# A change to a kernel

A Trainium2 kernel in raw Bass. Each change is traced through the code before it is run; then its result is given, and at the end why.

## The inputs

From the reference program:

~~~python
D_MODEL = 1024
BATCH = 1
SEQ = 256
DEPTH = 1
MEM_LEN = 256
MLA_NOPE = 128
MLA_ROPE = 64
MLA_V = 128
MLA_HEADS = D_MODEL // MLA_V
MLA_KV_RANK = 256
GLA_HEADS = 4
GLA_DK = D_MODEL // 2 // GLA_HEADS
GLA_DV = D_MODEL // GLA_HEADS
GLA_GATE_RANK = 16
GLA_GATE_NORMALIZER = 16.0
GLA_CHUNK = 64
MEM_HEADS = 4
MEM_DQK = 64
MEM_DV = D_MODEL // MEM_HEADS
N_BRANCHES = 3
D_FF = 4 * D_MODEL
ATTN_BLOCK = 128
ROPE_THETA = 10000.0
EPS = 1e-6
IN_SPLITS = (
    MLA_HEADS * (MLA_NOPE + MLA_ROPE),
    MLA_KV_RANK,
    MLA_ROPE,
    GLA_HEADS * GLA_DK,
    GLA_HEADS * GLA_DK,
    GLA_HEADS * GLA_DV,
    GLA_GATE_RANK,
    GLA_HEADS * GLA_DV,
    MEM_HEADS * MEM_DQK,
    N_BRANCHES * D_MODEL,
)
D_IN = sum(IN_SPLITS)
GRID_W = 64
CTX_LEN = 256
HEAD_DIM = 64
A_HEADS = 8
A_KV_HEADS = 2
A_GROUPS = A_HEADS // A_KV_HEADS
B_HEADS = 8
B_KV_HEADS = 2
B_GROUPS = B_HEADS // B_KV_HEADS
WINDOW = 128
BLOCK = 128
D_FF_2 = 2816
CONV_WIDTH = 3
LN_EPS = 1e-5
N_MOD = 6
def setup_inputs(seed=0):
    out = dict(first_inputs(seed))
    for name, value in second_inputs(seed + 1).items():
        if name != "x":
            out[name + "_2"] = value
    return out
def setup_inputs(seed=0):
    import zlib
    import numpy as np
    out = dict(_drawn_inputs(seed))
    spreads = {}
    factors = {'g_mix': 4.041,
     'b_gate': 8.0,
     'g_ckv': 8.0,
     'g_q_nope': 8.0,
     'g_k_nope': 8.0,
     'g_q_rope': 8.0,
     'g_k_rope': 8.0,
     'b_gla_gate': 8.0,
     'g_gla_out': 8.0,
     'g_mem': 8.0,
     'g_q_mem': 8.0,
     'g_k_mem': 8.0,
     'g_ffn': 3.334,
     'ctx_2': 8.0,
     'c_ctx_2': 6.141,
     'b_mod_2': 5.738,
     'b_in_2': 8.0,
     'attn_sink_2': 8.0,
     'q_norm_g_2': 8.0,
     'k_norm_g_2': 8.0,
     'w_branch_b_2': 2.958,
     'ln1_b_2': 2.876,
     'conv_b_2': 8.0,
     'ln2_b_2': 2.85}
    for name, (base, spread) in spreads.items():
        noise = np.random.default_rng([zlib.crc32(name.encode()), seed]).standard_normal(out[name].shape)
        drawn = base * np.exp(spread * noise) if base else spread * noise
        out[name] = jnp.asarray(drawn.astype(out[name].dtype))
    for name, factor in factors.items():
        out[name] = (out[name] * factor).astype(out[name].dtype)
    return out
~~~

## The kernel

This version passes the check below. Parts that the changes do not touch are left out, as marked.

~~~python
from contextlib import ExitStack
import numpy as np
import concourse.bass as bass
import concourse.mybir as mybir
F32 = mybir.dt.float32
F32R = mybir.dt.float32r
I32 = mybir.dt.int32
I8 = mybir.dt.int8
ALU = mybir.AluOpType
ACT = mybir.ActivationFunctionType
AX = mybir.AxisListType
P = 128
D = 1024
SEQ = 256
T = SEQ // P
KT = D // P
# ... lines 17 to 36 left out
COLS = 512
# ... lines 38 to 41 left out
    def done(self, ins):
        self.n += 1
        ins.then_inc(self.sem, 1)
        self.eng.wait_ge(self.sem, self.n if self.i is None else self.n + self.per * self.i)
# ... lines 46 to 51 left out
def panels():
    out = [(f"MK{c}", KT, 1) for c in range(3)]
    out += [("AQ", KT, 2)]
    out += [(n, KT, 1) for n in ("CK", "GQ", "GK", "V0", "V1", "R0", "R1", "Q0", "Q1", "Q2", "G20", "G21")]
    out += [(f"UKV{c}", KV_RANK // P, 1) for c in range(4)]
    out += [(f"G{b}{c}", KT, 1) for b in (1, 0) for c in range(2)]
    out += [("WO0", KT, 1), ("WO1", KT, 1), ("CX", KT, 2)]
    out += [(f"WU{c}", KT, 1) for c in range(D_FF // COLS)]
    out += [("WD0", D_FF // P, 1), ("WD1", D_FF // P, 1)]
    out += [(f"IN{c}", KT, 1) for c in range(7)]
    out += [("BA0", KT // 2, 1), ("BA1", KT // 2, 1), ("BB0", KT // 2, 1), ("BB1", KT // 2, 1)]
    out += [("OUT0", KT, 1), ("OUT1", KT, 1)]
    out += [(f"UP{c}", KT, 2) for c in range(FF2 // (COLS // 2))]
# ... lines 65 to 70 left out
        loads = [0] * RING
        for i, (name, kts, per_unit) in enumerate(panels()):
            self.no[name], self.unit[name] = i, len(self.landed)
            for u in range(len(self.landed), len(self.landed) + kts // UNIT):
                loads[u % RING] += 16 * per_unit
                self.landed.append(loads[u % RING])
                self.cols.append(NARROW.get(name, COLS))
        self.units = len(self.landed)
    def bank(self, name):
        return self.no[name] % 2, self.no[name] // 2
PLAN = Plan()
def uses(names, banks=2):
    return {n: (i % banks, i // banks) for i, n in enumerate(names)}
AB_KEYS, AB_QUERIES, AB_OUT = 12, 13, 18
AB_GATE = 2
MOD_CTX = 4
MOD_LOOP = 3
MOD_UNIT = 3
MOD_DOWN = (2, 8, 17, 21, 26)
MOD_TURN = (9, 14, 22, 27)
AB_STEPS = 2 * HEADS * T
AB_FILL = ["IN4", "IN5", "IN6", "BA0", "BA1"]
AB_LAST = 2
def ab_units(i):
    n, steps = (3 * KT + 2 * KT // 2) // UNIT - AB_LAST, AB_STEPS - 1
    return min(n, (2 * n * i + 3 * steps) // (2 * steps)) if i > 0 else 0
def ab_done(units):
    return next(i for i in range(AB_STEPS) if ab_units(i + 1) >= units)
IN_DONE, BA_DONE = [ab_done(4 * c) for c in (1, 2, 3)], ab_done(14)
def t_names():
    g = lambda n, k: [f"{n}.{i}" for i in range(k)]
    mod = lambda first, n: [f"{v}.{c}" for c in range(first, first + n) for v in ("mod", "modt")]
# ... lines 103 to 112 left out
    out += g("oab", 4)[2:] + g("ym", 4) + g("gate2", 2) + g("x3", 4)
# ... lines 114 to 124 left out
T_USE = uses(t_names())
# ... lines 126 to 128 left out
LT_ORDER = ["me", "h", "y", "hc", "h2", "x2", "oab", "ym", "x3"]
def hybrid_kernel(nc, a, out):
    ctx = ExitStack()
    with ctx:
        def sem(name):
            return ctx.enter_context(nc.semaphore(name))
        def sb(name, shape, dt=F32, scope=ctx):
            return scope.enter_context(nc.sbuf_tensor(name, shape, dt))
        acc = [ctx.enter_context(nc.psum_tensor(f"acc{i}", [P, T, COLS], F32)) for i in range(2)]
        tb = [ctx.enter_context(nc.psum_tensor(f"turned{i}", [P, COLS], F32)) for i in range(2)]
# ... lines 139 to 142 left out
        x = sb("x_res", [P, T, D])
        lta = [sb(f"lta_{n}", [P, KT, SEQ], F32R) for n in ("hi", "lo")]
        ident = sb("ident", [P, P])
        keep_past = sb("keep_past", [P, P])
        keep_next = sb("keep_next", [P, P])
        vcol = sb("vcol", [P, 96])
        ccol = sb("ccol", [P, 4, 2 * FT2])
        modc = sb("modc", [P, 48])
        modx = sb("modx", [P, 16])
        ln1c = sb("ln1c", [P, 16])
        x3c = sb("x3c", [P, 16])
        one_col = sb("one_col", [P, 1])
        sic = sb("sic", [P, 16])
        rot = sb("rot", [P, 2, T, 64])
        bias = sb("bias", [P, 2, COLS])
        wm = sb("wm", [P, KT // UNIT, UNIT, COLS])
        modrow = sb("modrow", [2, COLS])
        turn = sb("turn", [P, 2, COLS])
        prob = sb("prob", [P, 2, COLS])
        probT = sb("probT", [P, 2, COLS])
        work = sb("work", [P, T, D])
        stat = sb("stat", [P, 8, 16])
        soft = sb("soft", [P, 4, 10])
        gains = sb("gains", [P, 6 * 64 + DV_GLA + HEADS])
        ROWS, at = {}, 0
        for name, n in (("g_mem", 8), ("g_mix", 8), ("g_ffn", 8), ("g_ckv", 2), ("c_2", 8), ("c_ctx_2", 8),
                        ("g_q_nope", 1), ("g_k_nope", 1), ("b_gla_gate", 4), ("b_mod_2", 48)):
            ROWS[name] = (at, n)
            at += n
        assert at == 96
        def col(name, k=0, n=1):
            return vcol[:, ROWS[name][0] + k:ROWS[name][0] + k + n]
        GAIN, at = {}, 0
# ... lines 176 to 222 left out
        ltb = [sb(f"ltb_{n}", [P, KT, SEQ], F32R) for n in ("hi", "lo")]
# ... lines 224 to 229 left out
        diag = sb("diag", [P, KT, P])
# ... lines 231 to 233 left out
        qkv = sb("qkv", [P, T, 1536], F32, three)
# ... lines 235 to 239 left out
        ym = work
        three.close()
        four = ExitStack()
        lnrow = sb("lnrow", [P, 2, D], F32, four)
# ... lines 244 to 252 left out
        t_full = [sem(f"turned_full{i}") for i in range(2)]
        t_free = [sem(f"turned_free{i}") for i in range(2)]
# ... lines 255 to 258 left out
        mod_landed = [sem(f"mod_landed{i}") for i in range(KT // UNIT)]
# ... lines 260 to 273 left out
        def rope(eng, done, y1, y2, x1, x2, cos, sin, tmp):
# ... lines 275 to 279 left out
            done(eng.tensor_tensor(y2, y2, tmp, ALU.add))
# ... lines 281 to 343 left out
        def _(sp):
            for t in range(T):
                sp.dma_start(memx[:, t], a["mem"][t * P:(t + 1) * P, :]).then_inc(ev(f"mem{t}_landed"), 16)
            def bias_load(name):
                n = n_gate[name]
                sp.wait_ge(bias_used, n + 1)
                if name == "CX":
                    for j, first in enumerate((512, 1280)):
                        sp.dma_start(bias[:, n % 2, 256 * j:256 * j + 256],
# ... lines 353 to 357 left out
                sp.dma_start(bias[:, n % 2], src.partition_broadcast(P)).then_inc(bias_landed[n % 2], 16)
            def panel(name):
                for k in range(units_of(name)):
# ... lines 361 to 363 left out
                    sp.wait_ge(split_ready, u + 1)
                    if name.startswith("DN"):
                        for kk in range(UNIT):
                            r = (UNIT * k + kk) * P
                            sp.dma_start(raw[:, u % RING, kk], a["w_down_2"][r:r + P, COLS * int(name[2]):][:, 0:COLS])\
                              .then_inc(landed[u % RING], 16)
                        continue
                    for first, src in loads_of(name, k):
                        sp.dma_start(raw[:, u % RING, :, first:first + src.shape[2]], src)\
                          .then_inc(landed[u % RING], 16)
            for name in PLAN.no:
                if name.startswith("WU"):
                    if name == "WU0":
                        u0 = PLAN.unit[name]
                        with sp.Fori(0, D_FF // COLS) as c:
                            for k in range(KT // UNIT):
                                sp.wait_ge(split_ready, u0 + k + 1 + 4 * c)
                                sp.dma_start(raw[:, (u0 + k) % RING],
                                             rows(a["w_up"], k)[:, :, bass.ds(COLS * c, COLS)])\
                                  .then_inc(landed[(u0 + k) % RING], 16)
                elif name.startswith("UP"):
                    if name == "UP0":
                        u0 = PLAN.unit[name]
                        with sp.Fori(0, FF2 // 256) as c:
                            for k in range(KT // UNIT):
                                sp.wait_ge(split_ready, u0 + k + 1 + 4 * c)
                                for e in range(2):
                                    sp.dma_start(raw[:, (u0 + k) % RING, :, 256 * e:256 * e + 256],
# ... lines 392 to 395 left out
                if name == "MK0":
                    sp.dma_start(x[:], a["x"].rearrange("(t p) d -> p t d", p=P)).then_inc(ev("x_landed"), 16)
                    for row, (first, n) in list(ROWS.items())[1:]:
                        sp.dma_start(vrow[0][first:first + n, :], a[row].rearrange("(r c) -> r c", c=P))\
                          .then_inc(ev("rows_landed"), 16)
                if name == "MK1":
                    for k, src in enumerate((a["conv_w_2"][0], a["conv_w_2"][1], a["conv_w_2"][2], a["conv_b_2"])):
                        sp.dma_start(vrow[1 + k // 2][44 * (k % 2):44 * (k % 2) + 44, :],
                                     src.rearrange("(r c) -> r c", c=P)).then_inc(ev("conv_rows_landed"), 16)
                    for k, vec in enumerate(("ln1_g_2", "ln1_b_2")):
                        sp.dma_start(vrow[1][4 * FT2 + 8 * k:4 * FT2 + 8 * k + 8, :], a[vec].rearrange("(r c) -> r c", c=P))\
                            .then_inc(ev("conv_rows_landed"), 16)
                    sp.dma_start(stat[:, 7, 4:6].bitcast(I32), a["positions"].rearrange("(t p) -> p t", p=P),
                                  allow_slow_non_contiguous=True).then_inc(ev("pos_landed"), 16)
                if name == "G00":
                    b, k = T_USE["qr.1"]
                    sp.wait_ge(t_full[b], k + 1)
                    sp.dma_start(ar(8192, T, D), a["ctx_2"].rearrange("(t p) d -> p t d", p=P))\
                      .then_inc(ev("ctx_landed"), 16)
                if name == "OUT1":
                    b, k = T_USE["ym.3"]
                    sp.wait_ge(t_full[b], k + 1)
                    for i, v in enumerate(("ln1_g_2", "ln1_b_2")):
                        sp.dma_start(lnrow[:, i], a[v].partition_broadcast(P)).then_inc(ev("ln1_landed"), 16)
                if name == "UP10":
                    sp.wait_ge(ev("x3_residual"), 1)
                    for i, v in enumerate(("ln2_g_2", "ln2_b_2")):
                        sp.dma_start(lnrow[:, i], a[v].partition_broadcast(P)).then_inc(ev("ln2_landed"), 16)
            for t in range(T):
                sp.wait_ge(ev("y_ready"), t + 1)
                sp.dma_start(out[t * P:(t + 1) * P, :], x[:, t, :]).then_inc(stored, 16)
            sp.wait_ge(stored, 16 * T)
        @block.gpsimd
        def _(pool):
            order = Order(pool, pool_order)
            order.done(pool.memset(ident[:], 0.0))
            pool.affine_select(out=ident[:], in_=ident[:], compare_op=ALU.not_equal, fill=1.0, base=0,
                               pattern=[[-1, P]], channel_multiplier=1).then_inc(ev("ident_ready"), 1)
# ... lines 434 to 467 left out
            def mod_loads(first, n):
                with pool.Fori(first, first + n) as c:
                    for k in range(KT // UNIT):
                        pool.wait_ge(mod_free, 4 * c + k + 1)
                        pool.dma_start(wm[:, k], rows(a["w_mod_2"], k)[:, :, bass.ds(COLS * c, COLS)])\
# ... lines 473 to 499 left out
            b, k = T_USE["x2.0"]
            pool.wait_ge(t_full[b], k + 1)
# ... lines 502 to 515 left out
            b, k = T_USE["qA.1"]
            pool.wait_ge(t_full[b], k + 1)
# ... lines 518 to 522 left out
            b, k = T_USE["x3.3"]
            pool.wait_ge(t_full[b], k + 1)
            order.done(pool.tensor_tensor(x[:], x[:], lnrow[:, 0].unsqueeze(1).broadcast_to([P, T, D]), ALU.mult))
            pool.tensor_tensor(x[:], x[:], lnrow[:, 1].unsqueeze(1).broadcast_to([P, T, D]), ALU.add)\
# ... lines 527 to 546 left out
        def _(pe):
            pe.sem_inc(unit_used, RING)
            def unit(name, k, lhs, n=COLS, first_kt=None, i=None, per=0):
# ... lines 550 to 556 left out
                for t in range(T):
                    for kk in range(UNIT):
                        tok = slice(t * P, (t + 1) * P)
                        pairs = [(1, whi), (0, whi), (0, wlo)]
                        for j, (part, w) in enumerate(pairs):
                            ins = pe.matmul(acc[s][:, t, 0:n], lhs[part][:, kt0 + kk, tok], w[:, u % RING, kk, 0:n],
                                            start=(k == 0 and kk == 0 and j == 0),
                                            stop=(last and kk == UNIT - 1 and j == 2))
# ... lines 565 to 570 left out
            def t_begin(name):
                b, k = T_USE[name]
                pe.wait_ge(t_free[b], k + 1)
                return tb[b], t_full[b]
            def turn_tokens(name, src, kts=KT, ready=None, per=2, groups=None):
                for g in groups or range(kts // 2):
# ... lines 577 to 579 left out
                    for kk in range(2):
                        for t in range(T):
                            c = P * (2 * g + kk)
                            ins = pe.transpose(bank[:, 256 * kk + P * t:256 * kk + P * t + P],
                                               src[:, t, c:c + P], ident[:])
# ... lines 585 to 589 left out
            def attend(name, n, scores, blocks, values, fill_a=None, fill_b=None, after=None):
# ... lines 591 to 594 left out
                for i in range(n + 1):
                    if i + 1 < n:
                        score(i + 1)
                    if i < n:
# ... lines 599 to 603 left out
                        for j in range(blocks):
                            ins = pe.transpose(bank[:, P * j:P * j + P],
                                               prob[:, (STEPS[name][0] + i) % 2, P * j:P * j + P], ident[:])
# ... lines 607 to 609 left out
                    if i >= 1:
                        b, k = T_USE[f"{name}.PT{i - 1}"]
                        pe.wait_ge(t_free[b], k + 2)
                        bank, full = t_begin(f"{name}.O{i - 1}")
                        values(i - 1, bank, probT[:, (STEPS[name][0] + i - 1) % 2, :]).then_inc(full, 1)
                    if after:
                        after(i)
            def mod_panel(c):
                bank, full = t_begin(f"mod.{c}")
                if c == 0:
                    pe.wait_ge(ev("sic_ready"), 1)
                pe.wait_ge(mod_free, 4 * c + 4)
                for k in range(KT // UNIT):
                    pe.wait_ge(mod_landed[k], 16 * (c + 1))
                    for kk in range(UNIT):
                        kt = UNIT * k + kk
                        ins = pe.matmul(bank[0:2, :], sic[:, kt:kt + KT + 1:KT], wm[:, k, kk],
                                        start=(kt == 0), stop=(kt == KT - 1))
                    ins.then_inc(mod_free if kt < KT - 1 else full, 1)
            def mod_turn(c):
                b, k = T_USE[f"mod.{c}"]
                pe.wait_ge(t_free[b], k + 2)
                bank, full = t_begin(f"modt.{c}")
                for j in range(4):
                    ins = pe.transpose(bank[:, 2 * j:2 * j + 2], modrow[:, P * j:P * j + P], ident[0:2, 0:2])
                ins.then_inc(full, 1)
            def lt_wait(name, g=3):
                pe.wait_ge(lt_ready, lt_done(name, g))
            def vectors(g, src, n):
                bank, full = t_begin(f"vec.{g}")
                pe.transpose(bank[:, 0:n], src[0:n, :], ident[0:n, 0:n]).then_inc(full, 1)
            pe.wait_ge(ev("ident_ready"), 1)
            pe.wait_ge(ev("g_mem_landed"), 16)
            vectors(0, vrow[0], ROWS["g_mem"][1])
            for t in range(T):
                pe.wait_ge(ev(f"mem{t}_landed"), 16)
            turn_tokens("me", memx)
            panel("MK0", ltb, 256, new="me")
            pe.wait_ge(ev("rows_landed"), 16 * (len(ROWS) - 1))
            vectors(1, vrow[0], 96)
            panel("MK1", ltb)
# ... lines 651 to 664 left out
            for t in range(T):
                ins = pe.transpose(bank[:, P * t:P * t + P], aq[:, t, 0:P], ident[:])
            ins.then_inc(full, 1)
            panel("GQ", lta)
            b, k = T_USE["aT"]
            pe.wait_ge(t_free[b], k + 2)
# ... lines 671 to 685 left out
            for name in ("mqT", "mkT"):
                b, k = T_USE[name]
                pe.wait_ge(t_free[b], k + 2)
# ... lines 689 to 694 left out
            def mem_values(h, bank, pT):
                for t in range(T):
                    for kt in range(T):
                        ins = pe.matmul(bank[:, 256 * t:256 * t + 256], pT[:, 256 * t + P * kt:256 * t + P * kt + P],
                                        kvm[:, kt, 256 + 256 * h:512 + 256 * h], start=(kt == 0), stop=(kt == T - 1))
# ... lines 700 to 708 left out
            for g in ("gqT.0", "gqT.1", "gkT.0", "gkT.1"):
                b, k = T_USE[g]
                pe.wait_ge(t_free[b], k + 2)
# ... lines 712 to 755 left out
            for g in range(4):
                bank, full = t_begin(f"qn.{g}")
                for j in range(2):
                    for t in range(T):
                        c = 192 * (2 * g + j)
                        ins = pe.transpose(bank[:, 256 * j + P * t:256 * j + P * t + P], q[:, t, c:c + P], ident[:])
# ... lines 762 to 764 left out
            for g in range(2):
                bank, full = t_begin(f"qr.{g}")
                for j in range(2):
                    for t in range(T):
                        ins = pe.transpose(bank[:, 256 * j + P * t:256 * j + P * t + P],
                                           work[:, t, 0:512][:, P * (2 * g + j):P * (2 * g + j) + P], ident[:])
                ins.then_inc(full, 1)
            bank, full = t_begin("kp")
            for t in range(T):
                ins = pe.transpose(bank[:, P * t:P * t + P], kpe[:, t, :], ident[:])
            ins.then_inc(full, 1)
            pe.wait_ge(ev("k_normed"), 1)
            for g in range(4):
                bank, full = t_begin(f"kn.{g}")
                for j in range(2):
                    for t in range(T):
                        c = 256 * (2 * g + j)
                        ins = pe.transpose(bank[:, 256 * j + P * t:256 * j + P * t + P], kv[:, t, c:c + P], ident[:])
                ins.then_inc(full, 1)
            for g in ("kn.2", "kn.3"):
                b, k = T_USE[g]
                pe.wait_ge(t_free[b], k + 2)
# ... lines 787 to 794 left out
            def mla_values(h, bank, pT):
                for t in range(T):
                    for kt in range(t + 1):
                        ins = pe.matmul(bank[:, P * t:P * t + P], pT[:, P * (t + kt):P * (t + kt) + P],
                                        kv[:, kt, 256 * h + P:256 * h + 2 * P], start=(kt == 0), stop=(kt == t))
# ... lines 800 to 819 left out
            def up_turn(c, i=None):
                pe.wait_ge(up_done, c + 1 + (2 * i if i is not None else 0))
                for g in range(2):
                    b, k = T_USE[f"WU{c}.{g}"]
                    pe.wait_ge(t_free[b], k + 1 + (2 * i if i is not None else 0))
                    for kk in range(2):
                        for t in range(T):
                            ins = pe.transpose(tb[b][:, 256 * kk + P * t:256 * kk + P * t + P],
                                               up[c % 2][:, t, P * (2 * g + kk):P * (2 * g + kk) + P], ident[:])
                    ins.then_inc(t_full[b], 1)
# ... lines 830 to 849 left out
            for c in range(2):
                for k in range(D_FF // P // UNIT):
# ... lines 852 to 863 left out
                    if c == 0 and k % 2 == 0:
                        for g in range(2):
                            b, n = T_USE[f"WU{k // 2}.{g}"]
                            pe.wait_ge(t_free[b], n + 2)
# ... lines 868 to 877 left out
            def turn_keys(br):
                name = ("kA", "kB")[br]
                pe.wait_ge(ev(f"{name}_normed"), 1)
                for g in range(KVH):
                    bank, full = t_begin(f"{name}.{g}")
                    for j in range(2):
                        for t in range(T):
                            ins = pe.transpose(bank[:, 256 * j + P * t:256 * j + P * t + P],
                                               kdup[:, j, t, P * g:P * g + P], ident[:])
                    ins.then_inc(full, 1)
            def turn_queries(br):
                name = ("qA", "qB")[br]
                pe.wait_ge(ev(f"{name}_normed"), 1)
                for g in range(2):
                    bank, full = t_begin(f"{name}.{g}")
                    for j in range(2):
                        for t in range(T):
                            c = P * (2 * g + j)
                            ins = pe.transpose(bank[:, 256 * j + P * t:256 * j + P * t + P],
                                               work[:, t, c:c + P], ident[:])
                    ins.then_inc(full, 1)
            def turned(*names):
                for g in names:
                    b, k = T_USE[g]
                    pe.wait_ge(t_free[b], k + 2)
# ... lines 903 to 912 left out
            def ab_values(i, bank, pT):
                br, h, t = ab_step(i)
                for kt in range(4):
                    v = qkv[:, kt, 768 * br + 640:768 * br + 768] if kt < 2 else \
                        kvx[:, kt - 2, 256 * br + 128:256 * br + 256]
                    ins = pe.matmul(bank[:, 0:HD], pT[:, P * kt:P * kt + P], v[:, HD * (h // GROUP):][:, 0:HD],
                                    start=(kt == 0), stop=(kt == 3))
# ... lines 920 to 930 left out
            def turn_out(first, last):
                for g in range(first, last):
                    bank, full = t_begin(f"oab.{g}")
                    for kk in range(2):
                        for t in range(T):
                            c = P * (2 * g + kk)
                            ins = pe.transpose(bank[:, 256 * kk + P * t:256 * kk + P * t + P], oab[:, t, c:c + P], ident[:])
# ... lines 938 to 964 left out
            for name in ("BB0", "BB1"):
                for k in range(2):
                    if name == "BB1" and k == 1:
                        turn_tokens("ym", ym, ready="ym_ready", per=1, groups=(0, 1))
                    unit(name, k, ltb, first_kt=4 + 2 * k)
            for k in range(4):
                if k == 2:
                    turn_tokens("ym", ym, ready="ym_ready", per=1, groups=(2, 3))
                lt_wait("ym", k)
                unit("OUT0", k, lta)
            panel("OUT1", lta)
            gate_rows("gate2")
            turn_tokens("x3", x, ready="x3_ready")
            def conv_turn(c, i=None):
                s, k = PLAN.bank(f"UP{c}")
                pe.wait_ge(panel_out[s], k + 2 + (i if i is not None else 0))
                for g in range(2):
                    b, k = T_USE[f"UP{c}.{g}"]
                    pe.wait_ge(t_free[b], k + 1 + (2 * i if i is not None else 0))
                    for kk in range(2):
                        for t in range(T):
                            ins = pe.transpose(tb[b][:, 256 * kk + P * t:256 * kk + P * t + P],
                                               upv[c % 2][:, t, P * (2 * g + kk):P * (2 * g + kk) + P], ident[:])
                    ins.then_inc(t_full[b], 1)
# ... lines 989 to 1005 left out
        def _(act):
# ... lines 1007 to 1026 left out
            def lt_act(name, lt, groups=range(4), before=None):
                for g in groups:
                    if before:
                        before(g)
                    b, k = T_USE[f"{name}.{g}"]
                    act.wait_ge(t_free[b], k + 2)
# ... lines 1033 to 1037 left out
            def t_out(name, dst, n=COLS, scale=1.0, parts=None):
                b, k = T_USE[name]
                act.wait_ge(t_full[b], k + 1)
                act.activation(dst, tb[b][0:(parts or P), 0:n], ACT.Copy, scale=scale).then_inc(t_free[b], 1)
            def attend(name, n, exps, at_scores, at_turn, blocks, after=None):
# ... lines 1043 to 1049 left out
                for i in range(n):
                    ahead(at_turn(i))
                    if i >= 2:
                        b, k = T_USE[f"{name}.O{i - 2}"]
                        act.wait_ge(t_full[b], k + 1)
# ... lines 1055 to 1107 left out
            def mem_exps(i, slot, row, bank):
                for t in range(T):
                    ins = act.activation(prob[:, slot, 256 * t:256 * t + 256], bank[:, 256 * t:256 * t + 256], ACT.Exp,
                                         bias=soft[:, row, 2 + t:3 + t], scale=DQ_MEM ** -0.5,
                                         accum_out=soft[:, row, 4 + t:5 + t])
                return ins
            def mem_after(i):
                if i == 0:
                    evac("V1", gv[:, :, COLS:2 * COLS])
                elif i < 3:
# ... lines 1118 to 1124 left out
                    if i == 1:
                        act.wait_ge(ev("vec_ready"), 1)
                        act.activation(sic[:], vcol[:, ROWS["c_2"][0]:ROWS["c_2"][0] + 16], ACT.Sigmoid)\
# ... lines 1128 to 1135 left out
            b, k = T_USE[f"MEM.O{H_MEM - 1}"]
            act.wait_ge(t_full[b], k + 1)
# ... lines 1138 to 1175 left out
            b, k = T_USE["go.3"]
            act.wait_ge(t_free[b], k + 2)
# ... lines 1178 to 1185 left out
            sqrt("kk", stat[:, 2, 0:16])
# ... lines 1187 to 1197 left out
            def mla_exps(i, slot, row, bank):
                for t, (first, n) in enumerate(((0, P), (P, 2 * P))):
                    ins = act.activation(prob[:, slot, first:first + n], bank[:, first:first + n], ACT.Exp,
                                         bias=soft[:, row, 2 + t:3 + t], scale=(NOPE + ROPE) ** -0.5,
                                         accum_out=soft[:, row, 4 + t:5 + t])
# ... lines 1203 to 1224 left out
            def up_hi_of(c, i=None):
                d = 2 * i if i is not None else 0
                for g in range(2):
                    b, k = T_USE[f"WU{c}.{g}"]
                    act.wait_ge(t_full[b], k + 1 + d)
                    ft = 4 * c + 2 * g
                    dst = ff[0][:, ft:ft + 2, :] if i is None else ff[0][:, bass.ds(8 * i + ft, 2), :]
                    act.copy(dst.rearrange("p a b -> p (a b)"), tb[b][:]).then_inc(up_hi, 1)
# ... lines 1233 to 1276 left out
            def ab_exps(i, slot, row, bank):
                br, h = i // (HEADS * T), i % (HEADS * T) // T
                if br == 0:
                    act.activation(soft[:, row, 6:7], GAIN["attn_sink_2"][:, h:h + 1], ACT.Exp,
                                   bias=soft[:, row, 2:3], scale=-1.0)
                return act.activation(prob[:, slot, :], bank[:], ACT.Exp, bias=soft[:, row, 2:3],
                                      scale=HD ** -0.5, accum_out=soft[:, row, 4:5])
# ... lines 1284 to 1301 left out
            lt_act("ym", lta)
# ... lines 1303 to 1313 left out
            def conv_of(c, i=None):
# ... lines 1315 to 1317 left out
                for j in range(4):
                    b, k = T_USE[f"UP{c}.{j // 2}"]
                    act.wait_ge(t_full[b], k + 1 + 2 * d)
                    act.activation(cv[:, j], tb[b][:, 256 * (j % 2):256 * (j % 2) + 256], ACT.Identity,
                                   bias=tap[:, 3, j:j + 1], scale=tap[:, 1, j:j + 1]).then_inc(conv_lin, 1)
                b, k = T_USE[f"UP{c}.0"]
                act.wait_ge(t_free[b], k + 2 + 2 * d)
# ... lines 1325 to 1353 left out
        def _(dve):
            order = Order(dve, dve_order)
            done = order.done
            for s in panel_out + t_free + s_free:
                dve.sem_inc(s, 1)
            dve.sem_inc(split_ready, RING)
            dve.sem_inc(mod_free, KT // UNIT)
# ... lines 1361 to 1383 left out
            def biased(name, dst):
# ... lines 1385 to 1387 left out
                frees(name, dve.tensor_tensor(dst, p[:], bias[:, n % 2].unsqueeze(1).broadcast_to([P, T, COLS]),
                                              ALU.add))
                dve.sem_inc(bias_used, 1)
            def lt_dve(name, lt, scale=None, shift=None, groups=range(4), between=None):
# ... lines 1392 to 1396 left out
                for g in groups:
                    b, k = T_USE[f"{name}.{g}"]
                    if lt_done(name, g) > 2:
                        dve.wait_ge(lt_ready, lt_done(name, g) - 2)
                    dve.wait_ge(t_full[b], k + 1)
                    if scale is None:
                        ins = dve.tensor_copy(turn[:, g % 2], tb[b][:])
                    else:
                        for kk in range(2):
                            half, c = slice(256 * kk, 256 * kk + 256), 2 * g + kk
                            if shift is None:
                                ins = dve.tensor_scalar(turn[:, g % 2, half], tb[b][:, half], scale[:, c:c + 1], None,
                                                        ALU.mult)
                            else:
                                ins = dve.tensor_scalar(turn[:, g % 2, half], tb[b][:, half], scale[:, c:c + 1],
                                                        shift[:, c:c + 1], ALU.mult, ALU.add)
                    ins.then_inc(t_free[b], 1)
                    if between:
                        between(g)
                    if g > groups[0]:
                        low(g - 1)
                low(groups[-1])
            def spread(v, n):
                return v.unsqueeze(2).broadcast_to([P, v.shape[1], n])
            def squares(src, scratch, dst):
                done(dve.tensor_tensor(scratch, src, src, ALU.mult))
                done(dve.tensor_reduce(dst, scratch, AX.X, ALU.add))
            def var(view, n, eps=EPS):
                return dve.tensor_scalar(view, view, 1.0 / n, eps, ALU.mult, ALU.add)
            def inverse(name, view):
                dve.wait_ge(ev(f"{name}_std"), 1)
                done(dve.reciprocal(view, view))
            def mod_row(c):
                b, k = T_USE[f"mod.{c}"]
                dve.wait_ge(t_full[b], k + 1)
                dve.tensor_copy(modrow[:], tb[b][0:2, :]).then_inc(t_free[b], 1)
                dve.sem_inc(mod_free, 1)
            def mod_sum_tile(total, kt, c):
                w, factor = wm[:, kt // UNIT, kt % UNIT], sic[:, kt:kt + 1]
                if kt % UNIT == 0:
                    dve.wait_ge(mod_landed[kt // UNIT], 16 * (c + 1))
                if kt == 0:
                    done(dve.tensor_scalar(total, w, factor, None, ALU.mult))
                else:
                    done(dve.scalar_tensor_tensor(total, w, factor, total, ALU.mult, ALU.add))
                if kt % UNIT == UNIT - 1:
                    dve.sem_inc(mod_free, 1)
                if kt == KT - 1:
                    dve.sem_inc(mod_sum, 1)
            def mod_sums(c, pos):
                n = c - MOD_CTX
                if n >= MOD_LOOP + 2:
                    b, k = T_USE[f"mod.{c - 2}"]
                    dve.wait_ge(t_full[b], k + 1)
                for kt in range(KT):
                    if kt % UNIT == 0:
                        ahead(pos + kt // UNIT)
                    mod_sum_tile(msum[1][:, n % 2], kt, c)
            def mod_out(c):
                b, k = T_USE[f"mod.{c}" if c >= MOD_CTX else f"modt.{c}"]
                dve.wait_ge(t_full[b], k + 1)
                m = tb[b][:, 0:8].rearrange("p (j e) -> p j e", e=2)
                if c < 4:
                    done(dve.tensor_tensor(modx[:, 4 * c:4 * c + 4], m[:, :, 1], col("b_mod_2", 4 * c, 4), ALU.add))
                dve.tensor_tensor(modc[:, 4 * c:4 * c + 4], m[:, :, 0], col("b_mod_2", 4 * c, 4), ALU.add)\
                    .then_inc(t_free[b], 1)
                dve.wait_ge(t_free[b], k + 2)
            def attend(name, n, maxima, sums, weigh, at_scores, at_turn, after=None):
# ... lines 1465 to 1471 left out
                for i in range(n + 1):
# ... lines 1473 to 1479 left out
                    if i >= 1:
                        b, k = T_USE[f"{name}.O{i - 1}"]
                        dve.wait_ge(t_full[b], k + 1)
                        weigh(i - 1, soft[:, (STEPS[name][0] + i - 1) % 4, 8:10], tb[b]).then_inc(t_free[b], 1)
                    if after:
                        after(i)
            def vectors(g):
                b, k = T_USE[f"vec.{g}"]
                dve.wait_ge(t_full[b], k + 1)
                if g < 2:
                    first, n = ((0, 8), (8, 88))[g]
                    done(dve.tensor_copy(vcol[:, first:first + n], tb[b][:, first:first + n]))
                else:
                    if g == 2:
                        done(dve.tensor_copy(ln1c[:], tb[b][:, 4 * FT2:4 * FT2 + 16]))
                    done(dve.tensor_copy(ccol[:, 2 * (g - 2):2 * (g - 2) + 2],
                                         tb[b][:, 0:4 * FT2].rearrange("p (a c) -> p a c", a=2)))
                dve.sem_inc(t_free[b], 1)
            vectors(0)
            lt_dve("me", ltb, col("g_mem", 0, 8), between=lambda g: ahead(g - 2))
            for name, s in (("me", 0), ("h", 1)):
                ahead(2 + s)
                dve.wait_ge(ev(f"{name}_sum"), T)
                dve.tensor_scalar(stat[:, s, 2:4], stat[:, s, 0:2], 1.0 / D, EPS, ALU.mult, ALU.add)\
                    .then_inc(ev(f"{name}_var"), 1)
            for name, s in (("me", 0), ("h", 1)):
                inverse(name, stat[:, s, 2:4])
                if name == "me":
                    dve.sem_inc(ev("me_inverse"), 1)
            for t in range(T):
                dve.tensor_scalar(work[:, t], x[:, t], stat[:, 1, 2 + t:3 + t], None, ALU.mult)\
                   .then_inc(ev("h_scaled"), 1)
            ahead(PLAN.unit["MK1"])
            vectors(1)
            dve.sem_inc(ev("vec_ready"), 1)
            ahead(PLAN.unit["MK1"] + 2)
            dve.wait_ge(ev("grid_ready"), 1)
            dve.wait_ge(ev("pos_landed"), 16)
            done(dve.tensor_copy(stat[:, 7, 6:8], stat[:, 7, 4:6].bitcast(I32)))
            done(dve.tensor_copy(stat[:, 7, 8:9], stat[:, 7, 2:3].bitcast(I32)))
            freq = ar(13568, 64)
            for t in range(T):
                for first, n, p in ((0, 32, stat[:, 7, 6 + t:7 + t]), (32, 16, stat[:, 7, t:t + 1]),
                                    (48, 16, stat[:, 7, 8:9])):
                    done(dve.tensor_scalar(angle[:, t, first:first + n], freq[:, first:first + n], p, None, ALU.mult))
            magic = 1.5 * 2.0 ** 23
            done(dve.tensor_scalar(turns, angle, float(1 / (2 * np.pi)), magic, ALU.mult, ALU.add))
            done(dve.tensor_scalar(turns, turns, magic, None, ALU.subtract))
            rest = 2 * np.pi
            for bits in (5, 14, 23, 60):
                part = float(np.float32(np.floor(rest * 2.0 ** bits) / 2.0 ** bits)) if bits < 60 else \
                    float(np.float32(rest))
                rest -= part
                done(dve.scalar_tensor_tensor(angle, turns, -part, angle, ALU.mult, ALU.add))
# ... lines 1534 to 1536 left out
            dve.tensor_scalar(rot[:, 1], turns, -1.0, float(np.pi / 2), ALU.mult, ALU.add)\
# ... lines 1538 to 1555 left out
            b, k = T_USE["h.3"]
            dve.wait_ge(t_full[b], k + 1)
# ... lines 1558 to 1571 left out
            for g in range(2):
                b, k = T_USE[f"z.{g}"]
                dve.wait_ge(t_full[b], k + 1)
                for j in range(2):
                    ins = dve.tensor_scalar(zb[:, 2 * g + j, :], tb[b][:, 256 * j:256 * j + 256],
                                            col("b_gla_gate", 2 * g + j), None, ALU.add)
                ins.then_inc(t_free[b], 1)
                dve.wait_ge(t_free[b], k + 2)
# ... lines 1580 to 1593 left out
            done(dve.tensor_tensor_scan(arena[:, 6144:7168], arena[:, 13312:14336], arena[:, 11264:12288], 0.0,
                                        ALU.mult, ALU.add))
# ... lines 1596 to 1601 left out
            b, k = T_USE["ck"]
            dve.wait_ge(t_full[b], k + 1)
            for kk in range(2):
                ins = dve.tensor_scalar(turn[:, 0, 256 * kk:256 * kk + 256], tb[b][:, 256 * kk:256 * kk + 256],
                                        col("g_ckv", kk), None, ALU.mult)
            ins.then_inc(t_free[b], 1)
            dve.wait_ge(t_free[b], k + 2)
# ... lines 1609 to 1616 left out
            def mem_maxima(i, s, bank):
                done(dve.tensor_reduce(s[:, 0:2], bank[:].rearrange("p (t k) -> p t k", t=T), AX.X, ALU.max))
# ... lines 1619 to 1623 left out
            def mem_after(i):
                if 1 <= i < 3:
# ... lines 1626 to 1633 left out
                    if i == 1:
                        dve.wait_ge(ev("c_sig"), 1)
                        done(dve.tensor_tensor(sic[:], sic[:], vcol[:, ROWS["c_2"][0]:ROWS["c_2"][0] + 16], ALU.mult))
                        dve.sem_inc(ev("sic_ready"), 1)
            def gate_in_psum(name):
                p, n = panel_wait(name), n_gate[name]
                dve.wait_ge(bias_landed[n % 2], 16 * (n // 2 + 1))
                dve.tensor_tensor(p[:], p[:], bias[:, n % 2].unsqueeze(1).broadcast_to([P, T, COLS]), ALU.add)\
# ... lines 1642 to 1688 left out
            def weights(s):
# ... lines 1690 to 1694 left out
                mask = ident[:].bitcast(I32) if s == 0 else gmask[:, s - 2, :]
# ... lines 1696 to 1702 left out
            for g in ("gqT.0", "gqT.1", "gkT.0", "gkT.1"):
                b, k = T_USE[g]
                dve.wait_ge(t_free[b], k + 2)
# ... lines 1706 to 1726 left out
            for v in (modc[:, 8:16], modx[:, 8:16]):
                done(dve.tensor_scalar(v, v, 1.0, None, ALU.add))
# ... lines 1729 to 1734 left out
            done(dve.tensor_reduce(stat[:, 2, :], room, AX.X, ALU.add))
# ... lines 1736 to 1739 left out
            inverse("kk", stat[:, 2, :])
# ... lines 1741 to 1752 left out
            def mla_maxima(i, s, bank):
                diagonal = bank[:].rearrange("p (a b) -> p a b", b=256)[:, :, 0:P]
                done(dve.tensor_tensor(diagonal, diagonal, keep_past[:].unsqueeze(1).broadcast_to([P, 2, P]), ALU.add))
                done(dve.tensor_reduce(s[:, 0:1], bank[:, 0:P], AX.X, ALU.max))
                done(dve.tensor_reduce(s[:, 1:2], bank[:, P:3 * P], AX.X, ALU.max))
                return neg(s, 2, (NOPE + ROPE) ** -0.5)
            def mla_after(i):
                if i in (0, 3, 7):
                    gate_in_psum(("G11", "G00", "G01")[(i + 1) // 4])
                if i == 1:
                    gate_on("G11", r_gla)
                    done(dve.tensor_tensor(r_gla, r_gla, o_mem, ALU.add))
                elif i == 5:
                    mix(0)
            def mix(c):
                part, half = slice(COLS * c, COLS * c + COLS), H_MLA // 2
                for h in (half * (c + 1) - 2, half * (c + 1) - 1):
                    b, k = T_USE[f"MLA.O{h}"]
                    dve.wait_ge(t_free[b], k + 2)
                gate_on(f"G0{c}", o_mla)
                done(dve.tensor_tensor(r_gla[:, :, part], r_gla[:, :, part], o_mla[:, :, part], ALU.add))
# ... lines 1774 to 1781 left out
            for c in range(2):
                name, part = f"WO{c}", slice(COLS * c, COLS * c + COLS)
                p = panel_wait(name)
                frees(name, dve.tensor_tensor(x[:, :, part], x[:, :, part], p[:], ALU.add))
# ... lines 1786 to 1791 left out
            dve.tensor_scalar(stat[:, 1, 2:4], stat[:, 1, 0:2], 1.0 / D, EPS, ALU.mult, ALU.add)\
# ... lines 1793 to 1805 left out
            def up_lo(c, i=None):
                for g in range(2):
                    b, _ = T_USE[f"WU{c}.{g}"]
# ... lines 1809 to 1811 left out
                    dve.tensor_tensor(lo.rearrange("p a b -> p (a b)"), tb[b][:],
                                      hi.bitcast(F32).rearrange("p a b -> p (a b)"), ALU.subtract)\
                        .then_inc(t_free[b], 1)
# ... lines 1815 to 1818 left out
            with dve.Fori(0, MOD_LOOP) as i:
                order.enter(i, KT)
# ... lines 1821 to 1835 left out
            for c in range(2):
# ... lines 1837 to 1851 left out
                frees(name, dve.tensor_tensor(x[:, :, part], x[:, :, part], p[:], ALU.add))
# ... lines 1853 to 1863 left out
            def norm_sums(t):
                for v, s, _, square in normed(t):
                    done(dve.tensor_reduce(s, square, AX.X, ALU.add))
            biased("IN3", gate2[:, :, 0:COLS])
            def diagonals(name, first):
                for j in range(KT):
                    ins = dve.tensor_scalar(diag[:, j, :], ident[:], modc[:, first + j:first + j + 1], None, ALU.mult)
# ... lines 1871 to 1874 left out
            done(dve.scalar_tensor_tensor(x3c[:, 0:8], modc[:, 32:40], 1.0, ln1c[:, 0:8], ALU.add, ALU.mult))
            done(dve.scalar_tensor_tensor(x3c[:, 8:16], modc[:, 32:40], 1.0, ln1c[:, 8:16], ALU.add, ALU.mult))
            done(dve.tensor_tensor(x3c[:, 8:16], x3c[:, 8:16], modc[:, 24:32], ALU.add))
# ... lines 1878 to 1880 left out
            def ab_maxima(i, s, bank):
                br, h, t = ab_step(i)
                if br == 0:
                    far = bank[:, P * (1 - t):P * (1 - t) + P]
                    done(dve.tensor_tensor(far, far, (keep_past if t == 0 else keep_next)[:], ALU.add))
                done(dve.tensor_reduce(s[:, 0:1], bank[:], AX.X, ALU.max))
# ... lines 1887 to 1890 left out
            def ab_sums(i, s):
                if ab_step(i)[0] == 0:
                    done(dve.tensor_tensor(s[:, 4:5], s[:, 4:5], s[:, 6:7], ALU.add))
# ... lines 1894 to 1918 left out
            def merge(br, c):
# ... lines 1920 to 1923 left out
                if br == 0:
                    frees(name, dve.tensor_tensor(ym[:, :, part], p[:], g, ALU.mult))
                else:
                    for e in range(2):
# ... lines 1928 to 1930 left out
                        y = ym[:, :, part][:, :, half]
                        done(dve.tensor_tensor(y, y, g[:, :, half], ALU.add))
# ... lines 1933 to 1938 left out
            for c in range(2):
                merge(1, c)
                lt_dve("ym", lta, groups=(2 * c, 2 * c + 1))
            def layer_norm_sums(name, src):
                for g in range(2):
                    part = slice(COLS * g, COLS * g + COLS)
                    p = panel_wait(f"{src}{g}")
                    b, k = T_USE[f"{name[0]}.{g}"]
                    dve.wait_ge(t_free[b], k + 2)
                    for t in range(T):
# ... lines 1949 to 1953 left out
                        done(dve.scalar_tensor_tensor(x[:, t, part], x[:, t, part], ALPHA, work[:, t, part], ALU.mult,
                                                      ALU.add, accum_out=stat[:, 1, 8 + 2 * g + t:9 + 2 * g + t]))
                        if g == 1:
                            dve.tensor_scalar(stat[:, 1, 2 + t:3 + t], stat[:, 1, 8 + t:9 + t], stat[:, 1, 10 + t:11 + t],
                                              -1.0 / D, ALU.add, ALU.mult).then_inc(ev(f"{name[1]}_mean"), 1)
# ... lines 1959 to 1963 left out
            for g in range(2):
                b, k = T_USE[f"gate2.{g}"]
                dve.wait_ge(t_full[b], k + 1)
                dve.tensor_copy(gate_row[:, COLS * g:COLS * g + COLS], tb[b][:]).then_inc(t_free[b], 1)
            layer_norm_var("ln1")
            inverse("ln1", stat[:, 1, 4:6])
            for half in (slice(0, COLS), slice(COLS, D)):
                for t in range(T):
                    ins = dve.tensor_scalar(x[:, t, half], x[:, t, half], stat[:, 1, 2 + t:3 + t], stat[:, 1, 4 + t:5 + t],
                                            ALU.add, ALU.mult)
# ... lines 1974 to 1979 left out
            def conv_taps(c, i=None):
                d, cv = i if i is not None else 0, conv[c % 2]
                for pair in range(2):
                    b, _ = T_USE[f"UP{c}.{pair}"]
                    dve.wait_ge(conv_lin, 4 * c + 2 * pair + 2 + 8 * d)
                    for v, to, of in ((0, slice(1, SEQ), slice(0, SEQ - 1)), (2, slice(0, SEQ - 1), slice(1, SEQ))):
                        for e in range(2):
                            j = 2 * pair + e
                            ins = dve.scalar_tensor_tensor(cv[:, j, to], tb[b][:, 256 * e:256 * e + 256][:, of],
                                                           tap[:, v, j:j + 1], cv[:, j, to], ALU.mult, ALU.add)
                        done(ins)
                    dve.sem_inc(t_free[b], 1)
# ... lines 1992 to 2012 left out
            for t in range(T):
                done(dve.scalar_tensor_tensor(work[:, t, :], x[:, t, :], stat[:, 1, 2 + t:3 + t], lnrow[:, 0], ALU.add,
# ... lines 2015 to 2018 left out
            for t in range(T):
                dve.scalar_tensor_tensor(x[:, t, :], work[:, t, :], stat[:, 1, 4 + t:5 + t], lnrow[:, 1], ALU.mult, ALU.add)\
# ... lines 2021 to 2042 left out
~~~

## The check

Each version is built for the chip and then run in the instruction-level simulator with its race detector on. The run must end, and the outputs must be finite and agree with the reference within bounds. A version can fail by a data race, a semaphore race, a deadlock, NaN or inf, wrong values, a read of memory that it has not written, or a refusal by the build. The simulator fills memory that was never written with NaN and refuses most reads of bytes that still belong to an earlier tile.

## Change 1, to the kernel above

~~~diff
--- before.py
+++ after.py
@@ -412,9 +412,7 @@
                     sp.wait_ge(t_full[b], k + 1)
                     sp.dma_start(ar(8192, T, D), a["ctx_2"].rearrange("(t p) d -> p t d", p=P))\
                       .then_inc(ev("ctx_landed"), 16)
-                if name == "OUT1":
-                    b, k = T_USE["ym.3"]
-                    sp.wait_ge(t_full[b], k + 1)
+                if name == "IN3":
                     for i, v in enumerate(("ln1_g_2", "ln1_b_2")):
                         sp.dma_start(lnrow[:, i], a[v].partition_broadcast(P)).then_inc(ev("ln1_landed"), 16)
                 if name == "UP10":
~~~

### Trace

1. One hunk, in the sync-queue function. The condition for the two `ln1` row loads goes from `if name == "OUT1":` to `if name == "IN3":`, and the pair `b, k = T_USE["ym.3"]` / `sp.wait_ge(t_full[b], k + 1)` is dropped. Touched: `lnrow[:, 0]`, `lnrow[:, 1]`, semaphore `ln1_landed` (two DMAs of 16), and `t_full` of the bank of `ym.3`, which loses one waiter. Shapes and operands are unchanged.

2. Place in the queue. `panels()` lists `IN0`..`IN6`, then `BA0`, `BA1`, `BB0`, `BB1`, `OUT0`, `OUT1`. The load therefore moves forward by nine panels: from after OUT1's loads to after IN3's loads. The only waits in front of it on the sync queue are now those of the panel units, `sp.wait_ge(split_ready, u + 1)`. `dve.sem_inc(split_ready, RING)` presets that semaphore, so the last IN3 unit u passes once u + 1 - RING units have been split. That means raw slots have been freed, and says nothing about readers of attention data.

3. Semaphore counts. Do the counts of `ln1_landed` still work? Two increments of 16 come as before, and nothing else printed increments it. Its waiting lines are left out, but the total is unchanged, and an earlier arrival can satisfy a threshold wait. Dropping a `t_full` wait decrements nothing, and `T_USE["ym.3"]` is still awaited by the ACT and DVE code of `ym`. No deadlock arises from this.

4. Which bytes is `lnrow`? `qkv = sb("qkv", [P, T, 1536], F32, three)` is entered in scope `three`; then `three.close()`, `four = ExitStack()`, `lnrow = sb("lnrow", [P, 2, D], F32, four)`. Closing the scope returns its bytes, so `lnrow` reuses space from `three`. It takes 2 x 1024 x 4 = 8192 bytes per partition. `qkv` takes 2 x 1536 x 4 = 12288 bytes. Lines 231 to 233 are left out, so whether something small precedes `qkv` is not visible. If `qkv` is first, `lnrow` covers qkv[:, 0, 0:1536] (6144 bytes) and qkv[:, 1, 0:512] (2048 bytes). If other tiles of `three` precede it, they are stage-three tiles as well.

5. When is `qkv` live? Its width of 1536 is three panels of 512, which fits IN0, IN1 and IN2, while `biased("IN3", gate2[:, :, 0:COLS])` shows that IN3 goes elsewhere. Among its readers is `ab_values`: `v = qkv[:, kt, 768 * br + 640:768 * br + 768] if kt < 2`. For br = 0, kt = 0 this is qkv[:, 0, 640:768], byte offset 2560 to 3072 of `qkv`, inside the 8192 bytes. For br = 1, kt = 0 it is columns 1408:1536, offset 5632 to 6144, also inside. For kt = 1 the rows begin at 6144 + 2560 = 8704, outside when `qkv` comes first.

6. How late are those reads? `AB_STEPS = 2 * HEADS * T`, and `AB_FILL = ["IN4", "IN5", "IN6", "BA0", "BA1"]` is interleaved with the attention steps. So step 0 runs around IN4 on PE, a middle step during IN5 or IN6, and the late br = 1 steps near BA0/BA1. All of them come after IN3's matmuls on PE, whereas IN3's loads are issued ahead of those matmuls.

7. Is there a line ordering the new DMA after these reads? The old one did: `ym.3` is turned by PE after BB1 and some OUT0 units, so its `t_full` value implies that the attention matmuls before it had completed, since the Trainium skill's TensorE page states that matmuls complete in program order. That wait is gone. The remaining `split_ready` wait covers only splits up to IN3's ring distance, which precede the value matmuls. The DMA write is not ordered after the `ab_values` reads. The evacuation writes of IN2 and norm writes into `qkv` are not guarded by it either.

8. Could the DMA harmlessly precede everything? No: if it lands early, later writes to `qkv` destroy the ln1 rows, which Pool reads after `x3.3`; if it lands later, it replaces v for token tile 0. Both ends conflict, and nothing orders the DMA after the reads. The `UP10` reload of `lnrow` keeps its wait on `x3_residual` and is unaffected.

9. Weighing: counts, shapes and space stay sound. The single fault is the write of `lnrow` over live stage-three bytes without a wait. Values would probably also go wrong, but the race detector meets the unordered accesses during the run, before outputs are compared. Left open is only the exact overlay in lines 231 to 233; any first 8 KiB of that scope is likely attention data. Forecast: a data race.

Verdict before the run: it fails with a data race (chance of passing: 4 in 100).

### Result

The version failed with a data race.

~~~text
RaceCondition: Single-core race (core 0)
WRITE(qkv) without proper synchronization with prior op WRITE(lnrow) that updates ln1_landed to 32, but this WRITE only waited on ln1_landed >= 0. The prior op is SDMA packets on HWDGE queue of SP (qSPDynamicHW) engines 0,1,2,3,4,5,6,7,8,9,10,11,12,13,14,15 (#217 on engine 0).
Prior Instruction I-434 :  SP DMACopy out=[dt.float32@lnrow_set+1024:[[2048, 128], [1, 1024]]] in=[dt.float32@in_ln1_b_2_set:[[0, 128], [1, 1024]]] queue=qSPDynamicHW mode=Copy oob_is_err=True cce_op=AluOpType.bypass single_packet=False ant_dge_precooked=True  update:S[ln1_landed]+=16
Current Instruction I-8400 : DVE TensorTensor wait:S[bias_landed1]>=80 out=[dt.float32@qkv_set+1024:[[3072, 128], [1536, 2], [1, 512]]] in=[dt.float32@acc1_set:[[1024, 128], [1, 1024]], dt.float32@bias_set+512:[[1024, 128], [0, 2], [1, 512]]] op=AluOpType.add  update:S[panel_out1]++1
~~~

## Why change 1 failed

Another version passed the same check. Against the failing version (the hunks that bear on the fault; 5 others are left out):

~~~diff
--- before.py
+++ after.py
@@ -412,7 +415,9 @@
                     sp.wait_ge(t_full[b], k + 1)
                     sp.dma_start(ar(8192, T, D), a["ctx_2"].rearrange("(t p) d -> p t d", p=P))\
                       .then_inc(ev("ctx_landed"), 16)
-                if name == "IN3":
+                if name == "OUT1":
+                    b, k = T_USE["ym.3"]
+                    sp.wait_ge(t_full[b], k + 1)
                     for i, v in enumerate(("ln1_g_2", "ln1_b_2")):
                         sp.dma_start(lnrow[:, i], a[v].partition_broadcast(P)).then_inc(ev("ln1_landed"), 16)
                 if name == "UP10":
~~~

The DMA that fills `lnrow` no longer waits for stage three to finish with the bytes that it reuses. `qkv` lives in scope `three`; after `three.close()`, `lnrow` is taken from `four`. The message pairs I-434, the SP copy of `ln1_b_2` into `lnrow_set+1024`, with I-8400, a DVE add into `qkv_set+1024`, two rows of 512. That add is likely the IN2 evacuation: it writes `qkv[:, :, 1024:1536]`. If both tensors start at one address, `lnrow[:, 1]` holds bytes 4096 to 8192 and `qkv[:, 0, 1024:1536]` bytes 4096 to 6144.

SP issues the copy after IN3's loads, which can run ahead of IN2's evacuation. The DVE add waits on `bias_landed1`, never on `ln1_landed`, so the checker sees 0 where 32 is needed.

The repair restores `if name == "OUT1":` with `sp.wait_ge(t_full[b], k + 1)` for `ym.3`. PE turns `ym` after the attention that reads `qkv`, so the old contents are dead by then. This is a cure. The deciding rule, from the message, is that a DMA's write and another engine's write to shared bytes need a semaphore order; the Trainium skill's DMA page likewise makes the completion semaphore the ordering available. A chip would be harmed too (not run): an early copy is overwritten by projection results before the layer norm reads it, and a late one destroys `qkv`.

The trace in hindsight. The forecast was right. Steps 4, 7 and 8 decided it: the shared bytes, the dropped wait, and "if it lands early, later writes to `qkv` destroy the ln1 rows", which is the order reported. Steps 6 and 7 put the `ab_values` reads first; the pair reported is the evacuation write, which step 7 names only in its last sentence.

Step 2 is false in "The only waits in front of it on the sync queue are now those of the panel units": the same queue also holds `sp.wait_ge(bias_used, n + 1)` and the G00 wait on `qr.1`. Neither is shown to cover IN2's evacuation, and the race confirms that none does.

Step 4's overlay rested on left-out lines, as it said; the result settles that `lnrow` and `qkv` overlap. Step 6's placing of attention steps beside panels was inferred from `AB_FILL`.

To carry over. When a DMA into a buffer that reuses a closed scope's bytes is moved earlier or loses its wait, list the earlier tensor's writers as well as its readers, and find the semaphore wait that puts the DMA after the last of them.
